# Reworked start-up of the fused two-layer trunk: hand-ordered prologue with PE warm-up products, a split first weight load, a spread product order for the first projection, lambda constants moved into the conv phase, and pinned broadcast loads

A Trainium2 kernel in Tile, reviewed for correctness before it was run.

## The reference

~~~python
import math
import jax, jax.numpy as jnp
from jax import lax
import numpy as np
D_MODEL = 1024
BATCH = 1
SEQ = 512
DEPTH = 2
N_A_LAYERS = DEPTH // 2
N_B_LAYERS = DEPTH - N_A_LAYERS
HEAD_DIM = 64
N_HEADS = D_MODEL // (2 * HEAD_DIM)
D_FF = 2816
CONV_WIDTH = 3
Q_BLOCK = 128
NORM_EPS = 1e-6
kernel_name = "yoco_shortconv_diffattn_macaron"
def rmsnorm(x, g):
    xf = x.astype(jnp.float32)
    y = xf * lax.rsqrt(jnp.mean(xf * xf, axis=-1, keepdims=True) + NORM_EPS)
    return (y * g.astype(jnp.float32)).astype(x.dtype)
def swiglu(x, w_gu, w_down):
    gate, up = jnp.split(x @ w_gu, 2, axis=-1)
    return (jax.nn.silu(gate) * up) @ w_down
def short_gated_conv(xn, w_in, conv_k, w_out):
    b_gate, c_gate, z = jnp.split(xn @ w_in, 3, axis=-1)
    u = c_gate * z
    rhs = conv_k[:, None, :].astype(u.dtype)
    conv = lax.conv_general_dilated(
        u, rhs, window_strides=(1,), padding=[(CONV_WIDTH - 1, 0)],
        dimension_numbers=('NWC', 'WIO', 'NWC'), feature_group_count=u.shape[-1])
    return (b_gate * conv) @ w_out
def alibi_slopes(n_heads):
    return 2.0 ** (-8.0 * jnp.arange(1, n_heads + 1, dtype=jnp.float32) / n_heads)
def shared_kv(h, kv_norm_g, w_kv):
    Bsz, S, _ = h.shape
    k_flat, v_flat = jnp.split(rmsnorm(h, kv_norm_g) @ w_kv, 2, axis=-1)
    k = k_flat.reshape(Bsz, S, N_HEADS, 2, HEAD_DIM)
    v = v_flat.reshape(Bsz, S, N_HEADS, 2 * HEAD_DIM)
    return k, v
def diff_attention(xn, k, v, w_q, lam_params, subln_g, w_o, lambda_init):
    Bsz, S, _ = xn.shape
    q = (xn @ w_q).reshape(Bsz, S, N_HEADS, 2, HEAD_DIM)
    lp = lam_params.astype(jnp.float32)
    lam = jnp.exp(jnp.sum(lp[0] * lp[1])) - jnp.exp(jnp.sum(lp[2] * lp[3])) + lambda_init
    scale = HEAD_DIM ** -0.5
    n_blocks = S // Q_BLOCK
    q_blocks = q.reshape(Bsz, n_blocks, Q_BLOCK, N_HEADS, 2, HEAD_DIM).swapaxes(0, 1)
    slopes = alibi_slopes(N_HEADS)
    kpos = jnp.arange(S)
    def one_block(args):
        q_blk, start = args
        qpos = start + jnp.arange(Q_BLOCK)
        dist = (qpos[:, None] - kpos[None, :]).astype(jnp.float32)
        s = jnp.einsum('bqhcd,bkhcd->bhcqk', q_blk, k,
                       preferred_element_type=jnp.float32) * scale
        s = s - slopes[None, :, None, None, None] * dist
        s = jnp.where(dist >= 0, s, -jnp.inf)
        p = jax.nn.softmax(s, axis=-1)
        a = p[:, :, 0] - lam * p[:, :, 1]
        return jnp.einsum('bhqk,bkhe->bqhe', a, v)
    o = lax.map(one_block, (q_blocks, jnp.arange(n_blocks) * Q_BLOCK))
    o = o.swapaxes(0, 1).reshape(Bsz, S, N_HEADS, 2 * HEAD_DIM).astype(jnp.float32)
    o = o * lax.rsqrt(jnp.mean(o * o, axis=-1, keepdims=True) + NORM_EPS)
    o = o * subln_g.astype(jnp.float32) * (1.0 - lambda_init)
    return o.reshape(Bsz, S, N_HEADS * 2 * HEAD_DIM).astype(xn.dtype) @ w_o
def setup_inputs(seed: int = 0) -> dict:
    key = jax.random.key(seed)
    ks = jax.random.split(key, 16)
    D = D_MODEL
    nrm = lambda k, shape, fan_in: jax.random.normal(k, shape, jnp.float32) * fan_in ** -0.5
    x = jax.random.normal(ks[0], (BATCH, SEQ, D), jnp.float32)
    ffn_w_gu = nrm(ks[1], (DEPTH, 2, D, 2 * D_FF), D)
    ffn_w_down = nrm(ks[2], (DEPTH, 2, D_FF, D), D_FF)
    norm_g = 1.0 + 0.05 * jax.random.normal(ks[3], (DEPTH, 6, D), jnp.float32)
    conv_w_in = nrm(ks[4], (N_A_LAYERS, D, 3 * D), D)
    conv_k = nrm(ks[5], (N_A_LAYERS, CONV_WIDTH, D), CONV_WIDTH)
    conv_w_out = nrm(ks[6], (N_A_LAYERS, D, D), D)
    kv_norm_g = 1.0 + 0.05 * jax.random.normal(ks[7], (D,), jnp.float32)
    w_kv = nrm(ks[8], (D, 2 * D), D)
    attn_w_q = nrm(ks[9], (N_B_LAYERS, D, D), D)
    attn_lambda = 0.1 * jax.random.normal(ks[10], (N_B_LAYERS, 4, HEAD_DIM), jnp.float32)
    attn_subln_g = 1.0 + 0.05 * jax.random.normal(ks[11], (N_B_LAYERS, 2 * HEAD_DIM), jnp.float32)
    attn_w_o = nrm(ks[12], (N_B_LAYERS, D, D), D)
    return {"x": x, "ffn_w_gu": ffn_w_gu, "ffn_w_down": ffn_w_down, "norm_g": norm_g,
            "conv_w_in": conv_w_in, "conv_k": conv_k, "conv_w_out": conv_w_out,
            "kv_norm_g": kv_norm_g, "w_kv": w_kv, "attn_w_q": attn_w_q,
            "attn_lambda": attn_lambda, "attn_subln_g": attn_subln_g, "attn_w_o": attn_w_o}
def reference(x, ffn_w_gu, ffn_w_down, norm_g, conv_w_in, conv_k, conv_w_out,
              kv_norm_g, w_kv, attn_w_q, attn_lambda, attn_subln_g, attn_w_o):
    h = x
    k = v = None
    for l in range(DEPTH):
        g = norm_g[l]
        if l == N_A_LAYERS:
            k, v = shared_kv(h, kv_norm_g, w_kv)
        h = h + 0.5 * rmsnorm(swiglu(rmsnorm(h, g[0]), ffn_w_gu[l, 0], ffn_w_down[l, 0]), g[1])
        xn = rmsnorm(h, g[2])
        if l < N_A_LAYERS:
            mix = short_gated_conv(xn, conv_w_in[l], conv_k[l], conv_w_out[l])
        else:
            j = l - N_A_LAYERS
            lambda_init = 0.8 - 0.6 * math.exp(-0.3 * l)
            mix = diff_attention(xn, k, v, attn_w_q[j], attn_lambda[j],
                                 attn_subln_g[j], attn_w_o[j], lambda_init)
        h = h + rmsnorm(mix, g[3])
        h = h + 0.5 * rmsnorm(swiglu(rmsnorm(h, g[4]), ffn_w_gu[l, 1], ffn_w_down[l, 1]), g[5])
    return h
_drawn_inputs = setup_inputs
def setup_inputs(seed=0):
    import zlib
    import numpy as np
    out = dict(_drawn_inputs(seed))
    spreads = {}
    factors = {}
    for name, (base, spread) in spreads.items():
        noise = np.random.default_rng([zlib.crc32(name.encode()), seed]).standard_normal(out[name].shape)
        drawn = base * np.exp(spread * noise) if base else spread * noise
        out[name] = __import__('jax').numpy.asarray(drawn.astype(out[name].dtype))
    for name, factor in factors.items():
        out[name] = (out[name] * factor).astype(out[name].dtype)
    return out
~~~

## The kernel before

This version passed the check below.

~~~python
import math
from contextlib import ExitStack
import concourse.bass as bass
import concourse.tile as tile
from concourse import mybir
from concourse._compat import with_exitstack
from concourse.masks import make_identity
F32 = mybir.dt.float32
F32R = mybir.dt.float32r
BF16 = mybir.dt.bfloat16
I32 = mybir.dt.int32
AF = mybir.ActivationFunctionType
ALU = mybir.AluOpType
ET = mybir.EngineType
PSUM = bass.MemoryType.PSUM
DRAM = bass.MemoryType.DRAM
P = 128
D = 1024
S = 512
NT = S // P
KT = D // P
NF = 2816 // P
NH = 8
HD = 64
EPS = 1e-6
LAMBDA_INIT = 0.8 - 0.6 * math.exp(-0.3 * 1)
MASKED = 1e36
NHALF = 8
NWHOLE = 3
PLAIN = 4
LEFT = slice(0, 256)
RIGHT = slice(256, 512)
TAIL = 6
STAG = 3
CHAIN = 8.5
CHAIN_GAP = 5.0
FIRST = slice(0, 256)
SECOND = slice(256, 512)
ALL = slice(0, 512)
class Ahead:
    def __init__(self, make, bufs, count=None):
        self.make, self.bufs, self.count = make, bufs, count
        self.items, self.closed = [], set()
    def pump(self, upto=None):
        while self.count is None or len(self.items) < self.count:
            i = len(self.items)
            if upto is not None and i > upto:
                return
            if i >= self.bufs and (i - self.bufs) not in self.closed:
                return
            self.items.append(self.make(i))
    def get(self, i):
        self.pump(i if i >= len(self.items) else -1)
        return self.items[i]
    def done(self, i):
        self.closed.add(i)
        self.items[i] = None
        self.pump()
class Slots:
    def __init__(self, cap):
        self.cap, self.given = cap, []
    def free(self, n):
        i = len(self.given) - self.cap
        return all(self.given[j] for j in range(max(i, 0), max(i + n, 0)))
    def take(self):
        self.given.append(False)
        return len(self.given) - 1
    def give(self, i):
        self.given[i] = True
class Later:
    def __init__(self):
        self.now, self.queue = 0.0, []
    def tick(self, dt):
        self.now += dt
        while self.queue and self.queue[0][0] <= self.now:
            self.queue.pop(0)[1]()
    def add(self, delay, gap, fn):
        due = self.now + delay
        if self.queue:
            due = max(due, self.queue[-1][0] + gap)
        self.queue.append((due, fn))
    def keep(self, n):
        while len(self.queue) > n:
            self.queue.pop(0)[1]()
@with_exitstack
def trunk(ctx, tc, x, gu, dn, norm_g, cin, ck, cout, kvg, wk, wv, wq, lamp, subg, wo, out):
    nc = tc.nc
    const = ctx.enter_context(tc.tile_pool(name="const", bufs=1))
    small = ctx.enter_context(tc.tile_pool(name="small", bufs=1))
    hpool = ctx.enter_context(tc.tile_pool(name="hpool", bufs=1))
    xpool = ctx.enter_context(tc.tile_pool(name="xpool", bufs=1))
    wpool = ctx.enter_context(tc.tile_pool(name="wpool", bufs=1))
    work = ctx.enter_context(tc.tile_pool(name="work", bufs=1))
    psum = ctx.enter_context(tc.tile_pool(name="psum", bufs=1, space=PSUM))
    dram = ctx.enter_context(tc.tile_pool(name="dram", bufs=1, space=DRAM))
    later = Later()
    def acc_tile(name):
        return psum.tile([P, 2, 512], F32, tag="acc", bufs=3, name=name)
    def tp_tile(name):
        return psum.tile([P, 2, 512], F32, tag="tp", bufs=1, name=name)
    def col_pairs(ap):
        return [ap[i].rearrange("p u k c -> p u (k c)") for i in range(ap.shape[0])]
    def row_pairs(ap):
        v = ap.rearrange("(n u p) d -> n p u d", u=2, p=P)
        return [v[i] for i in range(v.shape[0])]
    half_slots, whole_slots = Slots(NHALF), Slots(NWHOLE)
    pairs, entries, index = [], [], {}
    def load_pair(i):
        raw = wpool.tile([P, 2, D], F32, tag="raw", bufs=2, name="raw")
        nc.sync.dma_start(raw, pairs[i])
        return raw
    raws = Ahead(load_pair, 2)
    def half_tile():
        return wpool.tile([P, 2, 512], F32R, tag="wf", bufs=NHALF, name="wf"), (half_slots, half_slots.take())
    def whole_tile():
        return wpool.tile([P, 2, 2, 512], F32R, tag="wt", bufs=NWHOLE, name="wt"), (whole_slots, whole_slots.take())
    class Unit:
        def __init__(self, pair, u, whole):
            self.pair, self.u, self.whole = pair, u, whole
        def free(self):
            return whole_slots.free(1) if self.whole else half_slots.free(2)
        def make(self):
            raw = raws.get(self.pair)[:, self.u, :]
            if self.whole:
                w, slot = whole_tile()
                split(w[:, :, 0, :], w[:, :, 1, :], raw.rearrange("p (a b) -> p a b", a=2))
                self.halves, self.slots = [(w[:, a, 0, :], w[:, a, 1, :]) for a in range(2)], [slot]
            else:
                got = [half_tile() for _ in range(2)]
                self.slots = [slot for _, slot in got]
                self.halves = [(w[:, 0, :], w[:, 1, :]) for w, _ in got]
                for a, (hi, lo) in enumerate(self.halves):
                    nc.scalar.activation(hi, raw[:, a * 512:(a + 1) * 512], AF.Copy)
                for a, (hi, lo) in enumerate(self.halves):
                    nc.vector.tensor_tensor(lo, raw[:, a * 512:(a + 1) * 512], hi.bitcast(F32), ALU.subtract)
            if self.u:
                raws.done(self.pair)
        def ready(self):
            pass
    class Sum:
        pending = []
        psum = None
        def __init__(self, pair, form):
            self.pair, self.form = pair, form
        def free(self):
            return half_slots.free(1)
        def make(self):
            raw = raws.get(self.pair)
            a11, a12, a21, a22 = (raw[:, u, h * 512:(h + 1) * 512] for u in range(2) for h in range(2))
            w, slot = half_tile()
            hi, lo = w[:, 0, :], w[:, 1, :]
            self.halves, self.slots = [(hi, lo)], [slot]
            plain = {"a11": a11, "a12": a12, "a22": a22}.get(self.form)
            if plain is not None:
                nc.scalar.activation(hi, plain, AF.Copy)
                nc.gpsimd.tensor_tensor(lo, plain, hi.bitcast(F32), ALU.subtract)
                Sum.flush()
            else:
                if self.form == "s2":
                    Sum.psum = tp_tile("sums")
                s0, s1 = Sum.psum[:, 0, :], Sum.psum[:, 1, :]
                if self.form == "s2":
                    nc.vector.tensor_tensor(s0, a21, a22, ALU.add)
                    nc.vector.tensor_tensor(s1, s0, a11, ALU.subtract)
                    src = s1
                elif self.form == "s1":
                    src = s0
                elif self.form == "s3":
                    Sum.flush()
                    nc.vector.tensor_tensor(s0, a11, a21, ALU.subtract)
                    src = s0
                else:
                    Sum.flush()
                    nc.vector.tensor_tensor(s1, a12, s1, ALU.subtract)
                    src = s1
                nc.scalar.activation(hi, src, AF.Copy)
                Sum.flush()
                Sum.pending.append((self, lambda: nc.vector.tensor_tensor(lo, src, hi.bitcast(F32), ALU.subtract)))
            if self.form == FORMS[-1]:
                raws.done(self.pair)
        @staticmethod
        def flush():
            while Sum.pending:
                Sum.pending.pop(0)[1]()
        def ready(self):
            if any(e is self for e, _ in Sum.pending):
                Sum.flush()
    FORMS = ("a11", "s2", "s1", "s3", "a12", "s4", "a22")
    def add_units(key, srcs, kind):
        for j, src in enumerate(srcs):
            pairs.append(src)
            for u in range(2):
                index[key, 2 * j + u] = len(entries)
                entries.append(Unit(len(pairs) - 1, u, kind(2 * j + u)))
    def add_sums(key, f, src):
        pairs.append(src)
        for form in FORMS:
            index[key, f, form] = len(entries)
            entries.append(Sum(len(pairs) - 1, form))
    def turns(at):
        return lambda j: (j + at) % 7 >= 4
    def add_gu(key, ap, first_whole):
        srcs = col_pairs(ap)
        add_units(key, srcs[:PLAIN], lambda j: first_whole <= j < first_whole + NWHOLE)
        for f in range(PLAIN, NF):
            add_sums(key, f, srcs[f])
    add_gu("gu00", gu[0, 0], 1)
    add_units("dn00", row_pairs(dn[0, 0]), turns(0))
    add_units("cin", col_pairs(cin), turns(3))
    add_units("cout", row_pairs(cout), turns(3 + 24))
    add_gu("gu01", gu[0, 1], 1)
    add_units("dn01", row_pairs(dn[0, 1]), turns(0))
    add_units("k", col_pairs(wk), turns(3))
    add_units("v", row_pairs(wv), turns(3 + KT))
    add_gu("gu10", gu[1, 0], 0)
    add_units("dn10", row_pairs(dn[1, 0]), turns(0))
    add_units("q", col_pairs(wq), turns(3))
    add_units("wo", row_pairs(wo), turns(3 + KT))
    add_gu("gu11", gu[1, 1], 0)
    add_units("dn11", row_pairs(dn[1, 1]), turns(0))
    raws.count = len(pairs)
    class Weights:
        made = 0
        def pump(self, upto=None):
            while self.made < len(entries) and entries[self.made].free():
                if upto is not None and self.made > upto:
                    return
                self.made += 1
                entries[self.made - 1].make()
        def get(self, *key):
            i = index[key]
            if i >= self.made:
                self.pump(i)
            assert i < self.made, key
            entries[i].ready()
            return entries[i].halves
        def done(self, *key):
            give(entries[index[key]].slots)
    def give(slots):
        for ring, i in slots:
            ring.give(i)
        weights.pump()
    weights = Weights()
    def proj(o, key, u, xk, cols, ks=range(KT)):
        w = weights.get(key, u)
        n = cols.stop - cols.start
        for k in ks:
            hi, lo = w[k // 4]
            c = slice(k % 4 * P, (k % 4 + 1) * P)
            xh, xl = xk(k)
            for a, b in ((hi, xh), (hi, xl), (lo, xh)):
                nc.tensor.matmul(o[:, cols], a[:, c], b[:, cols],
                                 start=(k == 0 and b is xh and a is hi), stop=(k == KT - 1 and a is lo))
            later.tick(3 * 0.21 * n / 512)
    def close(*key):
        weights.done(*key)
    def product(o, key, xk, first, last):
        hi, lo = weights.get(*key)[0]
        for k in range(4):
            c = slice(k * P, (k + 1) * P)
            xh, xl = xk(k)
            for a, b in ((hi, xh), (hi, xl), (lo, xh)):
                nc.tensor.matmul(o, a[:, c], b, start=(first and k == 0 and b is xh and a is hi),
                                 stop=(last and k == 3 and a is lo), skip_group_check=True)
            later.tick(3 * 0.21 * 256 / 512)
    def two_then_two(nf, tail, stag):
        seq = [(f, t) for f in range(nf - tail) for t in range(NT)]
        for g in ((0, 1), (2, 3)):
            seq += [(f, t) for f in range(nf - tail, nf - stag) for t in g]
            for t in g:
                seq += [(f, t) for f in range(nf - stag, nf)] + [(None, t)]
        return seq
    def down(key, seq, parts, finish, tp_token=0, bufs=3):
        first, last, used = {}, {}, {}
        for n, (f, t) in enumerate(seq):
            if f is not None:
                first.setdefault(t, f)
                last[t], used[f] = f, n
        items, item_of, end_of = [], {}, {}
        open_items = {}
        for n, (f, t) in enumerate(seq):
            if f is None:
                continue
            it = open_items.get(f)
            if it is None or (bufs < NH and n - end_of[it] > 8):
                it = open_items[f] = len(items)
                items.append((f, []))
            items[it][1].append(t)
            item_of[n], end_of[it] = it, n
        ring = Ahead(lambda i: parts(items[i][0], items[i][1]), bufs, len(items))
        y = {}
        for n, (f, t) in enumerate(seq):
            if f is None:
                finish(t, y[t])
                continue
            if t not in y:
                if t >= 2:
                    later.keep(0)
                y[t] = tp_tile("y") if t == tp_token else acc_tile("y")
            w = weights.get(key, f)
            ph, pl = ring.get(item_of[n])(t)
            for a, b in ((ph, 0), (ph, 1), (pl, 0)):
                for c in range(2):
                    nc.tensor.matmul(y[t][:, c, :], a, w[c][b],
                                     start=(f == first[t] and a is ph and b == 0),
                                     stop=(f == last[t] and a is pl))
            later.tick(6 * 0.216)
            if end_of[item_of[n]] == n:
                ring.done(item_of[n])
            if used[f] == n:
                close(key, f)
    ident = const.tile([P, P], F32, name="ident")
    make_identity(nc, ident)
    mhalf = const.tile([P, 1], F32, name="mhalf")
    spacer = small.tile([P, 16], F32, name="spacer")
    nc.gpsimd.memset(spacer, 0.0)
    nc.gpsimd.memset(mhalf, -0.5)
    lp = const.tile([P, 4, HD], F32, name="lp")
    le = const.tile([P, 2], F32, name="le")
    sg = const.tile([P, P], F32, name="sg")
    nlam = const.tile([P, 1], F32, name="nlam")
    dist = const.tile([P, S], F32, name="dist")
    def lambda_constants():
        nc.sync.dma_start(lp, lamp.partition_broadcast(P))
        nc.sync.dma_start(sg, subg.partition_broadcast(P))
        lj = work.tile([P, HD], F32, tag="junk", bufs=1, name="lj")
        for j in range(2):
            nc.vector.tensor_tensor_reduce(out=lj, in0=lp[:, 2 * j, :], in1=lp[:, 2 * j + 1, :], op0=ALU.mult,
                                           op1=ALU.add, scale=1.0, scalar=0.0, accum_out=le[:, j:j + 1])
        nc.scalar.activation(le, le, AF.Exp)
        nc.vector.tensor_tensor(nlam, le[:, 1:2], le[:, 0:1], ALU.subtract)
        nc.vector.tensor_scalar(nlam, nlam, -LAMBDA_INIT, None, ALU.add)
        nc.vector.tensor_scalar(sg, sg, 1.0 - LAMBDA_INIT, None, ALU.mult)
    def distances():
        dist_i = work.tile([P, S], I32, tag="tmp", bufs=2, name="dist_i")
        nc.gpsimd.iota(dist_i, pattern=[[-1, S]], base=S - P, channel_multiplier=1)
        nc.vector.tensor_copy(dist, dist_i)
        nc.gpsimd.affine_select(out=dist, in_=dist, pattern=[[-1, S]], compare_op=ALU.is_ge, fill=MASKED,
                                base=S - P, channel_multiplier=1)
    h = [hpool.tile([P, D], F32, name=f"h{t}") for t in range(NT)]
    def bcast(row, tag):
        g = work.tile([P, D], F32, tag=tag, bufs=1, name=tag)
        nc.sync.dma_start(g, row.partition_broadcast(P))
        return g
    def rstd(src, n, half=False, scale=1.0):
        junk = work.tile([P, D], BF16, tag="junk", bufs=1, name="junk")
        ss = small.tile([P, 1], F32, tag="ss", bufs=4, name="ss")
        nc.scalar.activation(junk[:, :n], src, AF.Square, scale=scale, accum_out=ss)
        m = 4.0 if half else 1.0
        b = small.tile([P, 1], F32, tag="rb", bufs=4, name="rb")
        nc.gpsimd.tensor_scalar(b, ss, m / n, m * EPS, ALU.mult, ALU.add)
        r = small.tile([P, 1], F32, tag="rs", bufs=4, name="rs")
        nc.gpsimd.tensor_tensor(r, b, mhalf, ALU.pow)
        return r
    def post_norm(t, y, g, half):
        yv = y.rearrange("p a b -> p (a b)")
        r = rstd(yv, D, half)
        tmp = work.tile([P, D], F32, tag="tmp", bufs=2, name="tmp")
        nc.vector.scalar_tensor_tensor(tmp, yv, r, g, ALU.mult, ALU.mult)
        nc.vector.tensor_tensor(h[t], h[t], tmp, ALU.add)
    x_hi = xpool.tile([P, KT, S], F32R, name="x_hi")
    x_lo = xpool.tile([P, KT, S], F32R, name="x_lo")
    def new_xT():
        return x_hi, x_lo
    def split(hi, lo, src):
        nc.scalar.activation(hi, src, AF.Copy)
        nc.vector.tensor_tensor(lo, src, hi.bitcast(F32), ALU.subtract)
    def to_xT(xT):
        return lambda ps, cols: split(xT[0][:, :, cols], xT[1][:, :, cols], ps)
    def pre_norm(t, targets, delay, ps_tile=tp_tile):
        r = rstd(h[t], D)
        for g, put in targets:
            xn = work.tile([P, D], F32, tag="tmp", bufs=2, name="xn")
            nc.vector.scalar_tensor_tensor(xn, h[t], r, g, ALU.mult, ALU.mult)
            def transposes(xn=xn, put=put):
                ps = ps_tile("xps").rearrange("p a (b c) -> p (a b) c", c=P)
                for k in range(KT):
                    nc.tensor.transpose(ps[:, k, :], xn[:, k * P:(k + 1) * P], ident)
                put(ps, slice(t * P, (t + 1) * P))
            later.add(delay, CHAIN_GAP, transposes)
    def by_halves(jobs, n):
        later.keep(2)
        for j in jobs[:n]:
            j(FIRST)
        later.keep(0)
        for j in jobs[:n]:
            j(SECOND)
        for j in jobs[n:]:
            j(ALL)
    def xk_of(xT):
        return lambda k: (xT[0][:, k, :], xT[1][:, k, :])
    def raw_blocks(pool):
        blocks = {}
        def place(f):
            if f // KT not in blocks:
                blocks[f // KT] = pool.tile([P, KT, S], F32, tag="praw", bufs=3, name="praw")
            return blocks[f // KT][:, f % KT, :]
        return place
    def raw_parts(pool, praws):
        def parts(f, toks):
            a, n = toks[0] * P, len(toks) * P
            ps = pool.tile([P, 2, S], F32R, tag="pair", bufs=3, name="psp")
            split(ps[:, 0, :n], ps[:, 1, :n], praws[f][:, a:a + n])
            def at(t):
                c = slice(t * P - a, (t + 1) * P - a)
                return ps[:, 0, c], ps[:, 1, c]
            return at
        return parts
    class RightFactors:
        def __init__(self, pool, xT):
            self.hi, self.lo = xT
            self.x = pool.tile([P, KT, S], F32, tag="praw", bufs=3, name="xr")
            for k in range(0, KT, 2):
                nc.gpsimd.tensor_tensor(self.x[:, k:k + 2, :], self.hi[:, k:k + 2, :].bitcast(F32),
                                        self.lo[:, k:k + 2, :].bitcast(F32), ALU.add)
            self.b11, self.b12, self.b21, self.b22 = (self.x[:, 4 * h:4 * h + 4, t] for h in range(2)
                                                      for t in (LEFT, RIGHT))
            self.t, self.slots = {}, {}
        def keep(self, name, src):
            w, self.slots[name] = whole_tile()
            w = w.rearrange("p a b (c d) -> p a (b c) d", d=256)
            split(w[:, 0, :, :], w[:, 1, :, :], src)
            self.t[name] = lambda k: (w[:, 0, k, :], w[:, 1, k, :])
        def one_three(self):
            self.s = work.tile([P, 4, 256], F32, tag="tmp", bufs=2, name="t1")
            nc.vector.tensor_tensor(self.s, self.b12, self.b11, ALU.subtract)
            self.keep("t1", self.s)
            s = work.tile([P, 4, 256], F32, tag="tmp", bufs=2, name="t3")
            nc.vector.tensor_tensor(s, self.b22, self.b12, ALU.subtract)
            self.keep("t3", s)
        def two(self):
            nc.vector.tensor_tensor(self.s, self.b22, self.s, ALU.subtract)
            self.keep("t2", self.s)
            nc.vector.tensor_tensor(self.s, self.b21, self.s, ALU.subtract)
        def four(self):
            split(self.hi[:, 0:4, RIGHT], self.lo[:, 0:4, RIGHT], self.s)
            quarter = lambda h, t: lambda k: (self.hi[:, 4 * h + k, t], self.lo[:, 4 * h + k, t])
            self.t.update(t4=quarter(0, RIGHT), b11=quarter(0, LEFT), b21=quarter(1, LEFT), b22=quarter(1, RIGHT))
        def done(self, name):
            give([self.slots[name]])
    def ffn(pool, l, i, xT, finish, halves=True, right=None):
        key = f"{l}{i}"
        praws = [None] * NF
        place = raw_blocks(pool)
        tiles = {}
        def job(f, cols):
            if f not in tiles:
                tiles[f] = acc_tile("gu")
            ps = tiles[f]
            for s in range(2):
                proj(ps[:, s, :], "gu" + key, 2 * f + s, xk_of(xT), cols)
                if cols.stop == S:
                    close("gu" + key, 2 * f + s)
            if cols.stop == S:
                sil = pool.tile([P, 2, S], F32, tag="pair", bufs=3, name="sil")[:, 0, :]
                nc.scalar.activation(sil, ps[:, 0, :], AF.Silu)
                praws[f] = place(f)
                nc.vector.tensor_tensor(praws[f], sil, ps[:, 1, :], ALU.mult)
        def seven(f, e):
            if e == 0:
                tiles["abc"] = [acc_tile(n) for n in "abc"]
            a, b, c = (t[:, e, LEFT] for t in tiles["abc"])
            tmp = work.tile([P, 4, 256], F32, tag="tmp", bufs=2, name="u")
            u1, u2, u3, g2 = (tmp[:, n, :] for n in range(4))
            su = pool.tile([P, 2, S], F32, tag="pair", bufs=3, name="su")
            def step(o, form, factor, first, last, then):
                product(o, ("gu" + key, f, form), right.t[factor], first, last)
                then()
                if f == NF - 1 and factor in right.slots:
                    right.done(factor)
                close("gu" + key, f, form)
            def after6():
                nc.vector.tensor_tensor(u2, b, u1, ALU.add)
            def after7():
                nc.vector.tensor_tensor(u3, b, u1, ALU.add)
                nc.vector.tensor_tensor(su[:, 1, RIGHT], c, u3, ALU.add)
            def after3():
                nc.vector.tensor_tensor(g2, c, u2, ALU.add)
                nc.scalar.activation(su[:, 0, RIGHT], g2, AF.Silu)
            def after4():
                nc.vector.tensor_tensor(su[:, 1, LEFT], b, u1, ALU.add)
                praws[f] = place(f)
                nc.gpsimd.tensor_tensor(praws[f], su[:, 0, :], su[:, 1, :], ALU.mult)
            step(a, "a11", "b11", True, True, lambda: nc.scalar.activation(u1, a, AF.Copy))
            step(b, "s2", "t2", True, True, after6)
            step(c, "s1", "t1", True, True, lambda: None)
            step(b, "s3", "t3", False, True, after7)
            step(a, "a12", "b21", False, True, lambda: nc.scalar.activation(su[:, 0, LEFT], a, AF.Silu))
            step(c, "s4", "b22", False, True, after3)
            step(b, "a22", "t4", False, True, after4)
        if halves:
            later.keep(2)
            for f in range(3):
                job(f, FIRST)
            later.keep(0)
            right = RightFactors(pool, xT)
        for f in range(PLAIN):
            job(f, SECOND if halves and f < 3 else ALL)
            if f == 1:
                right.one_three()
            if f == 2:
                right.two()
        right.four()
        with tc.manual_schedule(engines={ET.DVE, ET.Activation, ET.Pool}):
            for f in range(PLAIN, NF):
                seven(f, (f - PLAIN) % 2)
        g_post = bcast(norm_g[l, 1 if i == 0 else 5], "gpost")
        st = finish()
        down("dn" + key, two_then_two(NF, TAIL, STAG), raw_parts(pool, praws), lambda t, y: st(t, y, g_post, True))
    def conv(pool, xT, finish):
        taps = const.tile([P, KT, 3], F32, name="taps")
        nc.sync.dma_start(taps, ck)
        praws = [None] * KT
        place, place_u = raw_blocks(pool), raw_blocks(pool)
        tiles = {}
        def job_cz(ch):
            def go(cols):
                if ch not in tiles:
                    tiles[ch] = acc_tile("cz")
                ps = tiles[ch]
                for s in range(2):
                    proj(ps[:, s, :], "cin", 3 * ch + s, xk_of(xT), cols)
                    if cols.stop == S:
                        close("cin", 3 * ch + s)
                if cols.stop == S:
                    c = pool.tile([P, 2, S], F32, tag="pair", bufs=3, name="c")[:, 0, :]
                    nc.scalar.activation(c, ps[:, 0, :], AF.Copy)
                    u = place_u(ch)
                    nc.vector.tensor_tensor(u, c, ps[:, 1, :], ALU.mult)
                    cv = place(ch)
                    nc.vector.tensor_scalar(cv, u, taps[:, ch, 2:3], None, ALU.mult)
                    for sh in (1, 2):
                        nc.vector.scalar_tensor_tensor(cv[:, sh:], u[:, :S - sh], taps[:, ch, 2 - sh:3 - sh],
                                                       cv[:, sh:], ALU.mult, ALU.add)
                    praws[ch] = cv
            return go
        def job_b(ch):
            def go(cols):
                if (ch, "b") not in tiles:
                    tiles[ch, "b"] = acc_tile("b")
                ps = tiles[ch, "b"][:, 0, :]
                proj(ps, "cin", 3 * ch + 2, xk_of(xT), cols)
                if cols.stop == S:
                    close("cin", 3 * ch + 2)
                    nc.vector.tensor_tensor(praws[ch], praws[ch], ps, ALU.mult)
            return go
        jobs = []
        for ch in range(KT):
            jobs += [job_cz(ch), job_b(ch)]
        by_halves(jobs, 3)
        g_post = bcast(norm_g[0, 3], "gpost")
        st = finish()
        down("cout", two_then_two(KT, TAIL, STAG), raw_parts(pool, praws), lambda t, y: st(t, y, g_post, False))
    holder = {}
    def next_xT(row, make=new_xT, tp_token=0):
        def finish():
            g = bcast(row, "gpre")
            holder["xT"] = make()
            targets = [(g, to_xT(holder["xT"]))]
            def go(t, y, g_post, half):
                post_norm(t, y, g_post, half)
                pre_norm(t, targets, CHAIN, acc_tile if t < 2 and tp_token == 3 else tp_tile)
            return go
        return finish
    def store():
        def go(t, y, g_post, half):
            post_norm(t, y, g_post, half)
            nc.sync.dma_start(out[t * P:(t + 1) * P, :], h[t])
        return go
    kscr = dram.tile([NH, P, 2, S], F32, name="kscr")
    vscr = dram.tile([NT, P, D], F32, name="vscr")
    def kv_xT(pool):
        return tuple(pool.tile([P, KT, S], F32R, tag="praw", bufs=3, name="xkv") for _ in range(2))
    def shared_kv(pool, xkv):
        tiles = {}
        def job(hd):
            def go(cols):
                pr = hd // 2
                if pr not in tiles:
                    tiles[pr] = acc_tile("kps")
                ps = tiles[pr][:, hd % 2, :]
                proj(ps, "k", hd, xk_of(xkv), cols)
                if cols.stop == S:
                    close("k", hd)
                    kk = pool.tile([P, 2, S], F32R, tag="pair", bufs=3, name="kk")
                    split(kk[:, 0, :], kk[:, 1, :], ps)
                    nc.gpsimd.dma_start(kscr[hd], kk.bitcast(F32))
            return go
        by_halves([job(hd) for hd in range(6)], 6)
        distances()
        g = bcast(norm_g[1, 0], "gpre")
        holder["xT"] = new_xT()
        for t in range(NT):
            if t % 2 == 0:
                job(6 + t // 2)(ALL)
                later.keep(0)
            pre_norm(t, [(g, to_xT(holder["xT"]))], CHAIN)
        later.keep(0)
        holder["right"] = RightFactors(pool, holder["xT"])
        def parts(f, toks):
            def at(t):
                c = slice(t * P, (t + 1) * P)
                return xkv[0][:, f, c], xkv[1][:, f, c]
            return at
        def finish(t, y):
            for n in range(2):
                vs = pool.tile([P, 2, S], F32, tag="pair", bufs=3, name="vs")[:, 0, :]
                if n == 0:
                    nc.scalar.activation(vs, y[:, n, :], AF.Copy)
                else:
                    nc.vector.tensor_copy(vs, y[:, n, :])
                nc.gpsimd.dma_start(vscr[t][:, n * S:(n + 1) * S], vs)
        down("v", two_then_two(KT, TAIL, STAG), parts, finish)
    def attention(xT, finish):
        with tc.tile_pool(name="att", bufs=1, reuse_waits="tile") as pool:
            tiles, qs, ks, vs = {}, {}, {}, {}
            early = 5
            def q_tile(hd):
                if hd >= early:
                    return spare
                if hd // 2 not in tiles:
                    tiles[hd // 2] = acc_tile("qps")
                return tiles[hd // 2][:, hd % 2, :]
            def q_done(hd):
                close("q", hd)
                ps = q_tile(hd)
                q = pool.tile([P, 2, S], F32R, tag="q", bufs=early, name="q")
                nc.scalar.activation(q[:, 0, :], ps, AF.Copy, scale=-HD ** -0.5)
                nc.vector.scalar_tensor_tensor(q[:, 1, :], ps, -HD ** -0.5, q[:, 0, :].bitcast(F32),
                                               ALU.mult, ALU.subtract)
                qs[hd] = q
            def q_job(hd):
                def go(cols):
                    proj(q_tile(hd), "q", hd, xk_of(xT), cols)
                    if cols.stop == S:
                        q_done(hd)
                return go
            def load_k(hd):
                kt = pool.tile([P, 2, S], F32R, tag="k", bufs=2, name="k")
                nc.sync.dma_start(kt.bitcast(F32), kscr[hd])
                bias = pool.tile([P, S], F32, tag="bias", bufs=2, name="bias")
                nc.gpsimd.tensor_scalar(bias, dist, 2.0 ** -(hd + 1), 0.0, ALU.mult, ALU.add)
                ks[hd] = kt, bias
            def load_v(hd):
                vs[hd] = pool.tile([P, NT, P], F32, tag="v", bufs=2, name="v")
                nc.sync.dma_start(vs[hd], vscr[:, :, hd * P:(hd + 1) * P].rearrange("t p e -> p t e"))
            load_k(0)
            by_halves([q_job(hd) for hd in range(early)], early)
            lambda_constants()
            tp, misc = tp_tile("att_ps"), acc_tile("att_ps2")
            trs, av, spare = (tp[:, 0, :], misc[:, 1, :]), tp[:, 1, :], misc[:, 0, :]
            on, oT = {}, {}
            steps = [(hd, i) for hd in range(NH) for i in range(NT)]
            st = [{} for _ in steps]
            def scores(n):
                hd, i = steps[n]
                kt = ks[hd][0]
                rows, nn = slice(i * P, (i + 1) * P), max((i + 1) * P, 256)
                ps = acc_tile("sc")
                for c in range(2):
                    part = slice(c * HD, (c + 1) * HD)
                    for j, (a, b) in enumerate(((0, 0), (0, 1), (1, 0))):
                        nc.tensor.matmul(ps[:, c, :nn], qs[hd][part, a, rows], kt[part, b, :nn],
                                         start=(j == 0), stop=(j == 2))
                st[n]["ps"] = ps
            def biased(n):
                hd, i = steps[n]
                w = (i + 1) * P
                s = pool.tile([P, 2, S], F32, tag="s", bufs=2, name="s") if n % 2 else \
                    work.tile([P, 2, S], F32, tag="tmp", bufs=2, name="s")
                m = small.tile([P, 2], F32, tag="m", bufs=4, name="m")
                for c in range(2):
                    nc.vector.tensor_tensor_reduce(out=s[:, c, :w], in0=ks[hd][1][:, S - w:], in1=st[n]["ps"][:, c, :w],
                                                   op0=ALU.add, op1=ALU.min, scale=1.0, scalar=3e38,
                                                   accum_out=m[:, c:c + 1])
                st[n]["s"], st[n]["m"] = s, m
            def exps(n):
                w = (steps[n][1] + 1) * P
                s, m = st[n]["s"], st[n]["m"]
                z = small.tile([P, 2], F32, tag="z", bufs=4, name="z")
                for c in range(2):
                    nc.scalar.activation(s[:, c, :w], s[:, c, :w], AF.Exp, bias=m[:, c:c + 1], scale=-1.0,
                                         accum_out=z[:, c:c + 1])
                st[n]["z"] = z
            def combined(n):
                w = (steps[n][1] + 1) * P
                s, z = st[n]["s"], st[n]["z"]
                r = small.tile([P, 2], F32, tag="r", bufs=8, name="r")
                nc.vector.reciprocal(r, z)
                gm = small.tile([P, 1], F32, tag="gm", bufs=4, name="gm")
                nc.vector.scalar_tensor_tensor(gm, z[:, 0:1], r[:, 1:2], nlam, ALU.mult, ALU.mult)
                a = pool.tile([P, S], F32, tag="a", bufs=4, name="a")
                nc.vector.scalar_tensor_tensor(a[:, :w], s[:, 1, :w], gm, s[:, 0, :w], ALU.mult, ALU.add)
                st[n]["a"], st[n]["r"] = a, r
            def transposed(n):
                w, tr = (steps[n][1] + 1) * P, trs[n % 2]
                for j in range(w // P):
                    c = slice(j * P, (j + 1) * P)
                    nc.tensor.transpose(tr[:, c], st[n]["a"][:, c], ident)
                at = pool.tile([P, S], F32, tag="at", bufs=3, name="at")
                nc.scalar.activation(at[:, :w], tr[:, :w], AF.Copy)
                st[n]["at"] = at
            def values(n):
                hd, i = steps[n]
                o = av[:, i * P:(i + 1) * P]
                for j in range(i + 1):
                    nc.tensor.matmul(o, st[n]["at"][:, j * P:(j + 1) * P], vs[hd][:, j, :],
                                     start=(j == 0), stop=(j == i))
                r0 = st[n]["r"][:, 0:1]
                rr = small.tile([P, 1], F32, tag="rr", bufs=4, name="rr")
                nc.gpsimd.tensor_tensor(rr, rstd(o, P, scale=r0), r0, ALU.mult)
                st[n]["rs"] = rr
            def normed(n):
                hd, i = steps[n]
                if hd not in on:
                    on[hd] = pool.tile([P, S], F32, tag="on", bufs=3, name="on")
                nc.vector.scalar_tensor_tensor(on[hd][:, i * P:(i + 1) * P], av[:, i * P:(i + 1) * P],
                                               st[n]["rs"], sg, ALU.mult, ALU.mult)
                st[n].clear()
            def o_transposes(hd):
                if "t" not in oT:
                    oT["t"] = new_xT()
                hi, lo = oT["t"]
                for i in range(NT):
                    nc.tensor.transpose(spare[:, i * P:(i + 1) * P], on[hd][:, i * P:(i + 1) * P], ident)
                split(hi[:, hd, :], lo[:, hd, :], spare)
            N = len(steps)
            L_COMB = 1
            OT_AT = (12, 13, 17, 21, 25, 29)
            def iteration(n):
                ok = lambda d: 0 <= n - d < N
                if ok(L_COMB):
                    combined(n - L_COMB)
                if ok(L_COMB + 1):
                    transposed(n - L_COMB - 1)
                if ok(L_COMB + 2):
                    values(n - L_COMB - 2)
                if ok(0):
                    scores(n)
                    biased(n)
                    exps(n)
                if ok(L_COMB + 3):
                    normed(n - L_COMB - 3)
            for n in range(N):
                hd, i = steps[n]
                if i == 0:
                    if hd + 1 < NH:
                        load_k(hd + 1)
                    load_v(hd)
                iteration(n)
                nq = early + hd
                if nq < NH:
                    proj(q_tile(nq), "q", nq, xk_of(xT), ALL, range(2 * i, 2 * i + 2))
                    if i == NT - 1:
                        q_done(nq)
                if n in OT_AT:
                    o_transposes(OT_AT.index(n))
            for n in range(N, N + L_COMB + 4):
                later.add(0.0, 2.6, lambda n=n: iteration(n))
                if n == N:
                    later.add(0.0, 0.0, lambda: o_transposes(NH - 2))
            later.add(0.0, 2.6, lambda: o_transposes(NH - 1))
            g_post = bcast(norm_g[1, 3], "gpost")
            st_next = finish()
            def parts(f, toks):
                def at(t):
                    c = slice(t * P, (t + 1) * P)
                    hi, lo = oT["t"]
                    return hi[:, f, c], lo[:, f, c]
                return at
            seq = [(f, t) for f in range(6) for t in (0, 1)] + [(f, t) for f in (0, 1) for t in (2, 3)]
            for t in (0, 1):
                seq += [(f, t) for f in (6, 7)] + [(None, t)]
            seq += [(f, t) for f in range(2, 6) for t in (2, 3)]
            for t in (2, 3):
                seq += [(f, t) for f in (6, 7)] + [(None, t)]
            down("wo", seq, parts, lambda t, y: st_next(t, y, g_post, False), tp_token=3, bufs=NH)
    for t in range(NT):
        nc.sync.dma_start(h[t], x[t * P:(t + 1) * P, :])
        if t == 1:
            g0 = bcast(norm_g[0, 0], "gpre")
            raws.get(0)
    raws.pump()
    holder["xT"] = new_xT()
    first = [(g0, to_xT(holder["xT"]))]
    with tc.manual_schedule():
        for t in (0, 1):
            pre_norm(t, first, 0.0, acc_tile if t else tp_tile)
        later.keep(1)
        weights.pump(0)
        later.keep(0)
        weights.pump(1)
    for t in (2, 3):
        pre_norm(t, first, 4.0)
    with tc.tile_pool(name="big0", bufs=1, reuse_waits="tile") as pool:
        ffn(pool, 0, 0, holder["xT"], next_xT(norm_g[0, 2]))
        conv(pool, holder["xT"], next_xT(norm_g[0, 4]))
        ffn(pool, 0, 1, holder["xT"], next_xT(kvg, lambda: kv_xT(pool)))
        shared_kv(pool, holder["xT"])
        ffn(pool, 1, 0, holder["xT"], next_xT(norm_g[1, 2]), halves=False, right=holder["right"])
    attention(holder["xT"], next_xT(norm_g[1, 4], tp_token=3))
    with tc.tile_pool(name="big1", bufs=1, reuse_waits="tile") as pool:
        ffn(pool, 1, 1, holder["xT"], store)
def _col(w):
    import numpy as np
    n = w.shape[1] // P
    return np.ascontiguousarray(w.reshape(KT, P, n // 2, 2, P).transpose(2, 1, 3, 0, 4))
def kernel(**inputs):
    import numpy as np
    import concourse.bacc as bacc
    from concourse.bass_utils import run_bass_kernel_spmd
    v = {k: np.asarray(a) for k, a in inputs.items()}
    x = np.ascontiguousarray(v["x"].reshape(S, D))
    w = v["ffn_w_gu"]
    F = NF * P
    gu = np.empty((2, 2, NF, P, 2, KT, P), w.dtype)
    for l in range(2):
        for i in range(2):
            for s in range(2):
                part = w[l, i][:, s * F:(s + 1) * F].reshape(KT, P, NF, P)
                gu[l, i, :, :, s] = part.transpose(2, 1, 0, 3)
    ci = v["conv_w_in"][0]
    order = []
    for ch in range(KT):
        order += [D + ch * P, 2 * D + ch * P, ch * P]
    cin = _col(np.concatenate([ci[:, o:o + P] for o in order], axis=1))
    ck = np.ascontiguousarray(v["conv_k"][0].reshape(3, KT, P).transpose(2, 1, 0))
    wkv = v["w_kv"]
    arrays = {
        "x": x,
        "gu": gu,
        "dn": np.ascontiguousarray(v["ffn_w_down"]),
        "norm_g": np.ascontiguousarray(v["norm_g"]),
        "cin": cin,
        "ck": ck,
        "cout": np.ascontiguousarray(v["conv_w_out"][0]),
        "kvg": np.ascontiguousarray(v["kv_norm_g"]),
        "wk": _col(wkv[:, :D]),
        "wv": np.ascontiguousarray(wkv[:, D:]),
        "wq": _col(v["attn_w_q"][0]),
        "lamp": np.ascontiguousarray(v["attn_lambda"][0]),
        "subg": np.ascontiguousarray(v["attn_subln_g"][0]),
        "wo": np.ascontiguousarray(v["attn_w_o"][0]),
    }
    nc = bacc.Bacc("TRN2", target_bir_lowering=False, num_devices=1)
    args = {}
    for name, a in arrays.items():
        args[name] = nc.dram_tensor(name, a.shape, mybir.dt.from_np(a.dtype), kind="ExternalInput").ap()
    out = nc.dram_tensor("out", (S, D), F32, kind="ExternalOutput").ap()
    with tile.TileContext(nc) as tc:
        if True:
            trunk(tc, out=out, **args)
    r = run_bass_kernel_spmd(nc, [arrays], core_ids=[0])
    return r.results[0]["out"].reshape(1, S, D)
~~~

## The change

The change shortens the start of the kernel. The first loads, norms, transposes and weight splits go into one manually scheduled block. Dummy identity products keep TensorE busy while data arrives, and the first projection uses its high-part products first, so the low parts can arrive later. The lambda and sub-norm constants are prepared during the conv phase instead of inside attention, and small broadcast loads are pinned to their place in program order so the scheduler does not move them among the weight loads.

~~~diff
--- before.py
+++ after.py
@@ -106,9 +106,13 @@
     half_slots, whole_slots = Slots(NHALF), Slots(NWHOLE)
     pairs, entries, index = [], [], {}
     def load_pair(i):
         raw = wpool.tile([P, 2, D], F32, tag="raw", bufs=2, name="raw")
-        nc.sync.dma_start(raw, pairs[i])
+        if i == 0:
+            for u in range(2):
+                nc.sync.dma_start(raw[:, u, :], pairs[i][:, u, :])
+        else:
+            nc.sync.dma_start(raw, pairs[i])
         return raw
     raws = Ahead(load_pair, 2)
     def half_tile():
         return wpool.tile([P, 2, 512], F32R, tag="wf", bufs=NHALF, name="wf"), (half_slots, half_slots.take())
@@ -134,8 +138,18 @@
                 for a, (hi, lo) in enumerate(self.halves):
                     nc.vector.tensor_tensor(lo, raw[:, a * 512:(a + 1) * 512], hi.bitcast(F32), ALU.subtract)
             if self.u:
                 raws.done(self.pair)
+        def first(self):
+            got = [half_tile() for _ in range(2)]
+            self.slots, self.halves = [slot for _, slot in got], [(w[:, 0, :], w[:, 1, :]) for w, _ in got]
+            raw = raws.get(self.pair)[:, self.u, :]
+            def low(a):
+                hi, lo = self.halves[a]
+                nc.vector.tensor_tensor(lo, raw[:, a * 512:(a + 1) * 512], hi.bitcast(F32), ALU.subtract)
+            for a, (hi, lo) in enumerate(self.halves):
+                nc.scalar.activation(hi, raw[:, a * 512:(a + 1) * 512], AF.Copy)
+            return low
         def ready(self):
             pass
     class Sum:
         pending = []
@@ -226,8 +240,11 @@
                 if upto is not None and self.made > upto:
                     return
                 self.made += 1
                 entries[self.made - 1].make()
+        def first(self):
+            self.made = 1
+            return entries[0].first()
         def get(self, *key):
             i = index[key]
             if i >= self.made:
                 self.pump(i)
@@ -240,19 +257,21 @@
         for ring, i in slots:
             ring.give(i)
         weights.pump()
     weights = Weights()
-    def proj(o, key, u, xk, cols, ks=range(KT)):
+    def proj(o, key, u, xk, cols, ks=range(KT), spread=False):
         w = weights.get(key, u)
         n = cols.stop - cols.start
-        for k in ks:
-            hi, lo = w[k // 4]
+        order = [(k, a, b) for k in ks for a, b in ((0, 0), (0, 1), (1, 0))]
+        if spread:
+            order = [(k, 0, 0) for k in ks] + [(k, 1, 0) for k in ks[:4]] + [(k, 0, 1) for k in ks] + \
+                    [(k, 1, 0) for k in ks[4:]]
+        for j, (k, a, b) in enumerate(order):
             c = slice(k % 4 * P, (k % 4 + 1) * P)
-            xh, xl = xk(k)
-            for a, b in ((hi, xh), (hi, xl), (lo, xh)):
-                nc.tensor.matmul(o[:, cols], a[:, c], b[:, cols],
-                                 start=(k == 0 and b is xh and a is hi), stop=(k == KT - 1 and a is lo))
-            later.tick(3 * 0.21 * n / 512)
+            nc.tensor.matmul(o[:, cols], w[k // 4][a][:, c], xk(k)[b][:, cols],
+                             start=((k, a, b) == (0, 0, 0)), stop=((k, a) == (KT - 1, 1)))
+            if j % 3 == 2:
+                later.tick(3 * 0.21 * n / 512)
     def close(*key):
         weights.done(*key)
     def product(o, key, xk, first, last):
         hi, lo = weights.get(*key)[0]
@@ -320,18 +339,18 @@
     sg = const.tile([P, P], F32, name="sg")
     nlam = const.tile([P, 1], F32, name="nlam")
     dist = const.tile([P, S], F32, name="dist")
     def lambda_constants():
-        nc.sync.dma_start(lp, lamp.partition_broadcast(P))
-        nc.sync.dma_start(sg, subg.partition_broadcast(P))
+        tc.keep_in_program_order(nc.sync.dma_start(lp, lamp.partition_broadcast(P)))
+        tc.keep_in_program_order(nc.sync.dma_start(sg, subg.partition_broadcast(P)))
         lj = work.tile([P, HD], F32, tag="junk", bufs=1, name="lj")
         for j in range(2):
             nc.vector.tensor_tensor_reduce(out=lj, in0=lp[:, 2 * j, :], in1=lp[:, 2 * j + 1, :], op0=ALU.mult,
                                            op1=ALU.add, scale=1.0, scalar=0.0, accum_out=le[:, j:j + 1])
         nc.scalar.activation(le, le, AF.Exp)
         nc.vector.tensor_tensor(nlam, le[:, 1:2], le[:, 0:1], ALU.subtract)
         nc.vector.tensor_scalar(nlam, nlam, -LAMBDA_INIT, None, ALU.add)
-        nc.vector.tensor_scalar(sg, sg, 1.0 - LAMBDA_INIT, None, ALU.mult)
+        tc.keep_in_program_order(nc.vector.tensor_scalar(sg, sg, 1.0 - LAMBDA_INIT, None, ALU.mult))
     def distances():
         dist_i = work.tile([P, S], I32, tag="tmp", bufs=2, name="dist_i")
         nc.gpsimd.iota(dist_i, pattern=[[-1, S]], base=S - P, channel_multiplier=1)
         nc.vector.tensor_copy(dist, dist_i)
@@ -339,9 +358,9 @@
                                 base=S - P, channel_multiplier=1)
     h = [hpool.tile([P, D], F32, name=f"h{t}") for t in range(NT)]
     def bcast(row, tag):
         g = work.tile([P, D], F32, tag=tag, bufs=1, name=tag)
-        nc.sync.dma_start(g, row.partition_broadcast(P))
+        tc.keep_in_program_order(nc.sync.dma_start(g, row.partition_broadcast(P)))
         return g
     def rstd(src, n, half=False, scale=1.0):
         junk = work.tile([P, D], BF16, tag="junk", bufs=1, name="junk")
         ss = small.tile([P, 1], F32, tag="ss", bufs=4, name="ss")
@@ -447,9 +466,10 @@
             if f not in tiles:
                 tiles[f] = acc_tile("gu")
             ps = tiles[f]
             for s in range(2):
-                proj(ps[:, s, :], "gu" + key, 2 * f + s, xk_of(xT), cols)
+                proj(ps[:, s, :], "gu" + key, 2 * f + s, xk_of(xT), cols,
+                     spread=(key == "00" and f == 0 and cols == FIRST))
                 if cols.stop == S:
                     close("gu" + key, 2 * f + s)
             if cols.stop == S:
                 sil = pool.tile([P, 2, S], F32, tag="pair", bufs=3, name="sil")[:, 0, :]
@@ -508,9 +528,10 @@
         st = finish()
         down("dn" + key, two_then_two(NF, TAIL, STAG), raw_parts(pool, praws), lambda t, y: st(t, y, g_post, True))
     def conv(pool, xT, finish):
         taps = const.tile([P, KT, 3], F32, name="taps")
-        nc.sync.dma_start(taps, ck)
+        tc.keep_in_program_order(nc.sync.dma_start(taps, ck))
+        lambda_constants()
         praws = [None] * KT
         place, place_u = raw_blocks(pool), raw_blocks(pool)
         tiles = {}
         def job_cz(ch):
@@ -645,9 +666,8 @@
                 vs[hd] = pool.tile([P, NT, P], F32, tag="v", bufs=2, name="v")
                 nc.sync.dma_start(vs[hd], vscr[:, :, hd * P:(hd + 1) * P].rearrange("t p e -> p t e"))
             load_k(0)
             by_halves([q_job(hd) for hd in range(early)], early)
-            lambda_constants()
             tp, misc = tp_tile("att_ps"), acc_tile("att_ps2")
             trs, av, spare = (tp[:, 0, :], misc[:, 1, :]), tp[:, 1, :], misc[:, 0, :]
             on, oT = {}, {}
             steps = [(hd, i) for hd in range(NH) for i in range(NT)]
@@ -774,25 +794,46 @@
             seq += [(f, t) for f in range(2, 6) for t in (2, 3)]
             for t in (2, 3):
                 seq += [(f, t) for f in (6, 7)] + [(None, t)]
             down("wo", seq, parts, lambda t, y: st_next(t, y, g_post, False), tp_token=3, bufs=NH)
-    for t in range(NT):
-        nc.sync.dma_start(h[t], x[t * P:(t + 1) * P, :])
-        if t == 1:
-            g0 = bcast(norm_g[0, 0], "gpre")
-            raws.get(0)
-    raws.pump()
-    holder["xT"] = new_xT()
-    first = [(g0, to_xT(holder["xT"]))]
+    def idle_products(n):
+        for _ in range(n):
+            nc.tensor.matmul(idle[:, 0, :P], ident, ident, start=True, stop=True)
     with tc.manual_schedule():
+        for t in range(2):
+            nc.sync.dma_start(h[t], x[t * P:(t + 1) * P, :])
+        g0 = work.tile([P, D], F32, tag="gpre", bufs=1, name="g0")
+        nc.sync.dma_start(g0, norm_g[0, 0].partition_broadcast(P))
+        raws.pump()
+        for t in range(2, NT):
+            nc.sync.dma_start(h[t], x[t * P:(t + 1) * P, :])
+        holder["xT"] = new_xT()
+        first = [(g0, to_xT(holder["xT"]))]
+        idle = acc_tile("idle")
+        idle_products(24)
+        r = [rstd(h[t], D) for t in (0, 1)]
+        places = []
         for t in (0, 1):
-            pre_norm(t, first, 0.0, acc_tile if t else tp_tile)
-        later.keep(1)
-        weights.pump(0)
-        later.keep(0)
+            xn = work.tile([P, D], F32, tag="tmp", bufs=2, name="xn")
+            nc.vector.scalar_tensor_tensor(xn, h[t], r[t], g0, ALU.mult, ALU.mult)
+            ps = (acc_tile if t else tp_tile)("xps").rearrange("p a (b c) -> p (a b) c", c=P)
+            for k in range(KT):
+                nc.tensor.transpose(ps[:, k, :], xn[:, k * P:(k + 1) * P], ident)
+            places.append((ps, slice(t * P, (t + 1) * P)))
+        idle_products(5)
+        low = weights.first()
+        hi, lo = holder["xT"]
+        for ps, cols in places:
+            nc.scalar.activation(hi[:, :, cols], ps, AF.Copy)
+        low(0)
+        for ps, cols in places:
+            nc.vector.tensor_tensor(lo[:, :, cols], ps, hi[:, :, cols].bitcast(F32), ALU.subtract)
+        low(1)
         weights.pump(1)
-    for t in (2, 3):
-        pre_norm(t, first, 4.0)
+        weights.pump(2)
+        for t in (2, 3):
+            pre_norm(t, first, 6.0)
+            weights.pump(3)
     with tc.tile_pool(name="big0", bufs=1, reuse_waits="tile") as pool:
         ffn(pool, 0, 0, holder["xT"], next_xT(norm_g[0, 2]))
         conv(pool, holder["xT"], next_xT(norm_g[0, 4]))
         ffn(pool, 0, 1, holder["xT"], next_xT(kvg, lambda: kv_xT(pool)))
~~~

## The check

The check is the build for the chip, then a run in the instruction-level simulator with its race detector on. The run must end, and the outputs must be finite and agree with the reference within bounds. The ways it can end:

A. it passes
B. a data race: two accesses to the same memory (SBUF, PSUM or DRAM) that nothing orders, a PSUM bank conflict among them
C. a semaphore race: a wait that different increments can meet, or an increment or clear that is not ordered with a wait and can change what the wait sees
D. deadlock or hang: instructions wait on each other for ever, whether the build finds the cycle, the simulator stops, or the run times out
E. NaN or inf turns up in an output or on the way
F. wrong values: finite, but they differ from the reference by more than the check allows
G. a read of memory that was never written or still holds another tile's data, or an access out of bounds
H. the build refuses the kernel: no space, an operand or instruction that the hardware rules do not allow, or a check of the builder such as low-precision accumulation
I. the chip stops the program with an error

## The review, before the run

**Product order in `proj`.** The default order is the old triple: (0,0), (0,1), (1,0) for each k.
- With `spread`, the list is 8 + 4 + 8 + 4 = 24 products. Each (k, a, b) of the original set appears exactly once.
- The first product is (0,0,0), the only one with `start`. The last is (7,1,0), the only one with `stop`.
- The chunked q calls, `range(2 * i, 2 * i + 2)`, start only at k=0 and stop only at k=7.
- Ticks stay at one per three products. `w[k // 4][a]` matches the (hi, lo) tuples in `halves`.

**First weight unit.** Entry 0 is a half unit, since `first_whole` is 1.
- `Weights.first` sets `made = 1`, takes two `wf` slots and fills `halves` and `slots`. A later `get` and `close` therefore work.
- Both `low(0)` and `low(1)` are called before `weights.pump(1)` makes entry 1, whose `raws.done(0)` lets pair 2 load. All readers of raw 0 are emitted by then.
- Entries 1, 2 and 3 take the three `wt` slots. The second `weights.pump(3)` stops at `made = 4`.

**Raw ring.** `raws.pump()` makes pairs 0 and 1 and stops. Pair 0 arrives by two DMAs into disjoint halves, and each reader covers one half. The DMAs for pairs 2 and 3 wait on splits already in the block, and no earlier block load sits behind them on the sync queue.

**Slots inside the manual block.**
- `tmp` has two buffers for xn0 to xn3. xn2 and xn3 need only the transposes of xn0 and xn1, which come earlier on PE.
- `ss`, `rb` and `rs` have four buffers for four norms. `junk` has one, reused in order on ScalarE.
- The transposes of tokens 2 and 3 stay in `later`, due at 6 and 11. The three FIRST jobs advance about 15, and `later.keep(0)` precedes any SECOND read.

**PSUM.** `acc` has 3×2 banks and `tp` has 2, which fills all eight.
- `acc` order is idle, xps for token 1, gu0, gu1, gu2. gu1 can take idle's slot after the last warm-up product, and gu2 takes xps's slot after its hi and lo reads.
- `idle` is written only by TensorE and never read, so it cannot feed stale data.
- ScalarE may read token 1's banks while VectorE reads token 0's, but those banks differ. On one token, the subtract reads the `hi` that ScalarE wrote, so the two reads are ordered.

**Initialisation.** `ident` is built before the block. `x_hi` and `x_lo` columns 0:256 are fully written before the FIRST jobs read them.

**Lambda constants in conv.** `lp`, `sg`, `le` and `nlam` are single tiles in `const`, and only attention reads the results. `lj` takes the one `junk` slot after the last `rstd` of the previous down phase and before conv's own. `sg` is scaled once.

**Pinned instructions.** A pinned DMA is dangerous if it waits for a slot whose last reader sits behind it.
- Each `gpre` and `gpost` broadcast comes after every `post_norm` and `pre_norm` multiply that reads the previous row. Those multiplies are emitted at once; only the transposes are deferred.
- Raw loads ahead of the pin wait on splits emitted earlier, because `raws.done` follows the readers.
- The pinned `sg` multiply waits for its own DMA, and nothing that DMA needs comes later on VectorE. At conv start the deferred transposes hold both `tmp` slots, but lambda takes none.

**Least trust.** `tc.keep_in_program_order` is the least certain point: its exact meaning, and whether it accepts the return of `dma_start` and `tensor_scalar`. Every dependency found runs backwards in program order, so a strict reading does not deadlock either.

**Numerics.** Only the order of two fp32 accumulations changes.

Chances: A 87%, B 2%, C 1%, D 4%, E 0.5%, F 1.5%, G 1%, H 2.5%, I 0.5%.

Forecast: A

## The result

The version passed the check. It also gave the right result on a Trainium2 chip.

## Which parts matter

Each of these was run through the same check:

- the change without its part at lines 110 to 110 (from `nc.sync.dma_start(raw, pairs[i])`) of the kernel before: passed the check
- the change without its part at lines 649 to 794 (from `lambda_constants()`) of the kernel before: passed the check

## Why

The check passed with the race detector on, and a Trainium2 chip gave the right result. The mechanisms below are read from the code. The two left-out runs only bound them.

**First weight unit.** `self.made = 1` makes the bookkeeping agree with `return entries[0].first()`. `weights.pump(1)` therefore begins at entry 1.
- Both `low(0)` and `low(1)` come before that call. The lo halves are thus written before any projection reads them, and every reader of raw pair 0's first half is emitted before `raws.done(self.pair)` lets pair 2 load.
- Without `self.made = 1`, entry 0 would be built twice. Its first two `wf` slots would never be given back, and `half_slots.free` would later stay false until `assert i < self.made, key` fired (not run).
- Without `low(1)`, the last four products of the spread order would read memory that was never written (not run).

**Spread order.** The list holds 8 + 4 + 8 + 4 = 24 products, the same set as the plain order.
- `start=((k, a, b) == (0, 0, 0))` is true once, on the first product, and the stop test is true only on the last, (7, 1, 0).
- A start test of `k == 0` alone would fire on three products of each group. By the Trainium skill's PSUM page, each such matmul clears the bank's written bits and overwrites, so earlier sums would be lost (not run).

**PSUM.** `acc` has three slots of two banks and `tp` has one, which makes eight banks.
- `idle = acc_tile("idle")` has banks of its own, so the `start=True` of the warm-up products cannot clear the bits of another group.
- The later projections wait for slots whose last users are earlier in program order. For idle's slot these are the last warm-up products. For token 1's slot they are its hi and lo reads.

**Ring of `tmp`.** There are two buffers, and the block makes four `xn` tiles. The third and fourth wait for the transposes of the first two, which stand earlier in the same block. If those transposes had also been put in `later`, DVE could have waited for work placed after it (not run).

**Tokens 2 and 3.** `pre_norm(t, first, 6.0)` makes their transposes due at 6 and 11. The three FIRST jobs advance the clock by 6 × 2.52 ≈ 15, and `later.keep(0)` flushes whatever is left before any SECOND job reads those columns.

**Lambda constants.** `lp`, `le`, `sg` and `nlam` are single tiles in `const`. Outside `lambda_constants` only attention reads any of them (`nlam` and `sg`), so writing them in conv is early but safe. The function reloads `sg` before it scales it.

**Pins.** Each pinned `bcast` comes after the multiplies that read the previous row of its tag, because `post_norm` defers nothing and `pre_norm` only its transposes.

**Left-out runs.**
- Keeping the single load of pair 0 also passed, so splitting it is not needed for correctness.
- Restoring lines 649 to 794 also passed. Read against the diff, that version keeps the old prologue beside the spread order and calls `lambda_constants()` in both conv and attention. The spread order then does not depend on the new prologue, and a second call does no harm because `sg` is loaded afresh.

**Not settled.** No run isolates the pins, the spread order or the warm-up products. What `tc.keep_in_program_order` enforces is not shown, and no timing is given.

## On a chip

A simulator pass alone leaves open how the engines line up on silicon. The chip run reported here gave the right result, but whether the warm-up products help is not shown. The Trainium skill's tensor engine page says the activity window behind the clock gate is free-running, so the benefit can vary between runs.

## The review in hindsight

The forecast was right. The deciding step was to look for a pinned or manually ordered instruction that waits for something placed after it, and to close each case: "Those multiplies are emitted at once; only the transposes are deferred."

The same method closed the `tmp` ring, where the third and fourth `xn` get their buffers after transposes that stand earlier on PE. Counting the spread products and placing `start` and `stop` settled the wrong-value risk of the new order. Noting that both `low` calls come before `weights.pump(1)` settled the raw ring.

The place it trusted least, `tc.keep_in_program_order`, was a fair choice, since nothing shown defines it. The argument that every dependency found runs backwards covers a strict reading too.

One point is thin. For `idle` the review argues that it is never read; the stronger reason, that its banks are its own, is only implied by its slot count. A start flag in a shared bank could disturb another group even when its output is never read.

## What to carry to other kernels

When a prologue is ordered by hand, list each tile that reuses a slot and check that the last user of the old tile, reader or writer, stands earlier in program order, deferred work included. When the products of an accumulation are reordered, check that the set is unchanged and that the start flag falls once, on the first one issued. Give dummy matmuls a bank of their own while they run, because by the Trainium skill's PSUM page a starting matmul clears the written bits of its whole bank in the quadrants it writes. A setup routine that is moved is safer when it reloads what it then scales.
